# A change to a kernel

A Trainium2 kernel in raw Bass. Each change is traced through the code before it is run; then its result is given, and at the end why.

## The inputs

From the reference program:

~~~python
D_MODEL = 1024
BATCH = 1
SEQ = 256
DEPTH = 2
HEAD_DIM = 64
N_ATTN_HEADS = 8
N_KV_HEADS = 2
GQA_GROUP = N_ATTN_HEADS // N_KV_HEADS
ATTN_WIDTH = N_ATTN_HEADS * HEAD_DIM
KV_WIDTH = N_KV_HEADS * HEAD_DIM
ROPE_DIM = HEAD_DIM // 4
ROPE_THETA = 500000.0
DILATED_PATTERNS = ((128, 1), (512, 4), (2048, 16))
ATTN_BLOCK = 128
SSM_HEAD_DIM = 64
SSM_HEADS = 16
SSM_INNER = SSM_HEADS * SSM_HEAD_DIM
SSM_GROUPS = 2
D_STATE = 128
CONV_WIDTH = 4
CHUNK = 128
CONV_CH = SSM_INNER + 2 * SSM_GROUPS * D_STATE
MIX_WIDTH = ATTN_WIDTH + SSM_INNER
Q_END = ATTN_WIDTH
K_END = Q_END + KV_WIDTH
V_END = K_END + KV_WIDTH
Z_END = V_END + SSM_INNER
XBC_END = Z_END + CONV_CH
IN_PROJ = XBC_END + SSM_HEADS
FFN_HIDDEN = ((8 * D_MODEL + 3 * 256 - 1) // (3 * 256)) * 256
EPS = 1e-5
DEPTH_2 = 4
N_HEADS = D_MODEL // HEAD_DIM
D_FF = 2816
NORM_EPS = 1e-6
N_MIXERS = 3
REL_BUCKETS = 32
REL_MAX_DIST = 1024
QBLK = 128
A_KV_HEADS = 2
A_WINDOW = 128
B_KV_GROUPS = 4
CMP_LEN = 32
def setup_inputs(seed=0):
    out = dict(first_inputs(seed))
    for name, value in second_inputs(seed + 1).items():
        if name != "x":
            out[name + "_2"] = value
    return out
def setup_inputs(seed=0):
    import zlib
    import numpy as np
    out = dict(_drawn_inputs(seed))
    spreads = {}
    factors = {}
    for name, (base, spread) in spreads.items():
        noise = np.random.default_rng([zlib.crc32(name.encode()), seed]).standard_normal(out[name].shape)
        drawn = base * np.exp(spread * noise) if base else spread * noise
        out[name] = __import__('jax').numpy.asarray(drawn.astype(out[name].dtype))
    for name, factor in factors.items():
        out[name] = (out[name] * factor).astype(out[name].dtype)
    return out
~~~

## The kernel

This version passes the check below. Parts that the changes do not touch are left out, as marked.

~~~python
import math
from contextlib import ExitStack
import numpy as np
import concourse.bass as bass
from concourse import mybir
F32 = mybir.dt.float32
F32R = mybir.dt.float32r
I32 = mybir.dt.int32
ALU = mybir.AluOpType
ACT = mybir.ActivationFunctionType
AX_X = mybir.AxisListType.X
P = 128
# ... lines 13 to 96 left out
    def __init__(self, kind, block=0, layer=0, half=0, j=0):
        self.kind, self.block, self.layer, self.half, self.j = kind, block, layer, half, j
# ... lines 99 to 109 left out
KINDS = {
    "hybrid": (14, 20, 4, 4),
    "A": (5, 9, 8, 8),
    "B": (15, 19, 16, 8),
    "C": (12, 16, 8, 8),
}
DUPS = {"hybrid": 2, "A": 2, "B": 2, "C": 0}
# ... lines 117 to 121 left out
OUT_SLOTS = {"hybrid": 6, "A": 4, "B": 4, "C": 4}
def build_block(nc, T, out, stages):
    a = b = units = pairs = proj = gains = dups = outs = pre = post = 0
    for k, s in enumerate(stages):
# ... lines 126 to 130 left out
        post += s.kind in ("A", "B", "C") or (s.kind == "ffn" and s.block == 2)
# ... lines 132 to 136 left out
        else:
            n = KINDS[s.kind]
            proj, a, units, pairs = proj + n[0] - (4 if s.kind == "B" else 0), a + n[1], units + n[2], pairs + n[3]
# ... lines 140 to 143 left out
    with ctx:
# ... lines 145 to 182 left out
        probs = [ar(at, 768).rearrange("p (h c) -> p h c", h=2) for at in (15360, 16128, 6144)]
# ... lines 184 to 234 left out
        rden = sm(8).rearrange("p (b c) -> p b c", b=2)
# ... lines 236 to 269 left out
        score_ready, soft_ready, exp_ready, rden_ready, prob_ready = sem("score_ready"), sem("soft_ready"), sem("exp_ready"), sem("rden_ready"), sem("prob_ready")
# ... lines 271 to 290 left out
        def slot_sources(s, i):
            w_in = {"hybrid": "w_in", "A": "a_w_in_2", "B": "b_w_in_2", "C": "c_w_in_2"}[s.kind]
            w_out = {"hybrid": "w_out", "A": "a_w_out_2", "B": "b_w_out_2", "C": "c_w_out_2"}[s.kind]
            l = s.layer if s.kind == "hybrid" else s.j if s.kind == "A" else 0
# ... lines 295 to 297 left out
            if s.kind == "B" and B_SLOTS[min(i, 14)][0] == "w1":
# ... lines 299 to 301 left out
            if i < n_proj:
                c0, width = proj_columns(s, i)
                src = T[w_in][l].rearrange("(k p) n -> p k n", p=P)[:, :, c0:c0 + width]
# ... lines 305 to 308 left out
        def proj_columns(s, i):
# ... lines 310 to 313 left out
            if s.kind == "B":
# ... lines 315 to 317 left out
            if s.kind == "A":
# ... lines 319 to 322 left out
        def proj_no(s, i):
            return s.proj0 + i - (4 if s.kind == "B" and i > 7 else 0)
# ... lines 325 to 442 left out
        def pre_dve(dve, s):
# ... lines 444 to 451 left out
            if s.kind == "B":
# ... lines 453 to 548 left out
        def down_pe(lhs_hi, lhs_lo, w_hi, w_lo, start, stop):
            for t in range(NT):
                for c in range(2):
                    for i, (l, w) in enumerate(((lhs_hi, w_hi), (lhs_hi, w_lo), (lhs_lo, w_hi))):
# ... lines 553 to 574 left out
        def ffn_last_pe(pe, s):
            def bank_pe(pm, t, c, stop):
                w = slice(c * 512, (c + 1) * 512)
                for i, (l, r) in enumerate(((h_hi, hi_b), (h_hi, lo_b), (h_lo, hi_b))):
# ... lines 579 to 697 left out
        def mixer_sync(sp, s):
            if s.kind == "B":
# ... lines 700 to 703 left out
            for i in range(KINDS[s.kind][1]):
# ... lines 705 to 708 left out
                if s.kind == "B":
# ... lines 710 to 716 left out
        def proj_modes(s):
            return {"hybrid": [{"q": "f", "kv": "m", "xbc": "f"}.get(kind, "t") for kind, _ in HY_SLOTS], "A": "fmfff",
                    "B": [{"g": "t", "v": "t", "w1": "w"}.get(kind, "f") for kind, _ in B_SLOTS], "C": "fft" * 4}[s.kind]
        def proj_pe(pe, s, i):
# ... lines 721 to 737 left out
            for job in jobs:
                o0, c0, w = job[1:4]
                for kt in range(KT):
                    wh, wl = w_hi[:, kt, c0:c0 + w], w_lo[:, kt, c0:c0 + w]
# ... lines 742 to 756 left out
        def evacuate(eng, s, i, copy):
            n, p = s.a0 + i, proj_no(s, i)
            eng.wait_ge(a_used, n + 1)
            copy(gu[:, p % 2, :]).then_inc(proj_out[p % 2], 1)
        def scaled(out, bank, rows=slice(0, P)):
            n = out.shape[1]
            return nc.vector.tensor_tensor(out, bank.rearrange("p (u t) -> p u t", u=n),
                                           rb[rows, :].unsqueeze(1).broadcast_to([out.shape[0], n, SEQ]), ALU.mult)
        def by_token(out, bank, func=ACT.Copy, factor=None):
            for t in range(NT):
                ins = nc.scalar.activation(out[:, t, :], bank[:, t, :], func, scale=(rstdx if factor is None else factor)[:, t:t + 1])
            return ins
        def out_ready(pe, s, k):
            if s.kind == "hybrid" and k >= 4:
                pe.wait_ge(yturn_lo, 4 * s.layer + (k - 4) // 2 + 1)
            else:
                pe.wait_ge(o_lo, s.pair0 + k + 1)
        def last_out_pe(pe, s):
            r = OUT_SLOTS[s.kind] - 1
            n = s.a0 + KINDS[s.kind][0] + r
            def bank_pe(t, c, e):
                k = 2 * r + e
                l_hi, l_lo = oT_hi[:, k, t * P:(t + 1) * P], oT_lo[:, k, t * P:(t + 1) * P]
                w = slice(e * D + c * 512, e * D + (c + 1) * 512)
                for i, (l, w) in enumerate(((l_hi, hi_a[:, n % 2, w]), (l_hi, lo_a[:, n % 2, w]), (l_lo, hi_a[:, n % 2, w]))):
                    mm = nc.tensor.matmul(acc[:, 2 * t + c, :], l, w, start=False, stop=(e == 1 and i == 2))
                return mm
            pe.wait_ge(a_lo, n + 1)
            out_ready(pe, s, 2 * r)
            for t, c in ((0, 0), (0, 1), (1, 0)):
                bank_pe(t, c, 0)
            out_ready(pe, s, 2 * r + 1)
            for c in range(2):
                bank_pe(0, c, 1).then_inc(out_done, 1)
            bank_pe(1, 1, 0)
            bank_pe(1, 0, 1).then_inc(out_done, 1)
            bank_pe(1, 1, 1).then_inc(a_used, 1)
        def unit(s, w):
            if s.kind == "hybrid":
                g = 2 * w // (H1 // KV1)
                return w, 0, kT1[:, g, :], (v1, g * HD, g * HD), C("dilated").unsqueeze(1).broadcast_to([P, 2, 384])
            if s.kind == "A":
                g = 2 * w // 8
                return w, 0, kT2[:, g, :], (v2, g * HD, g * HD), bias[:, 2 * w:2 * w + 2, :]
            if s.kind == "B":
                u, br = w // 2, w % 2
                g = 2 * u // 4
                return u, br, kT2[:, 4 * br + g, :], (v2b, 256 * br + g * HD, 256 * br + g * HD), bias[:, 2 * u:2 * u + 2, :]
            return w, 0, kT2[:, w, :], (v2, 2 * w * HD, (2 * w + 1) * HD), bias[:, 2 * w:2 * w + 2, :]
        def n_units(s):
            return KINDS[s.kind][2]
        def soft_max_dve(dve, s, k):
            g = s.unit0 + k
            b, prob = g % 2, probs[g % 3]
            if s.kind == "A":
                nc.vector.tensor_tensor(prob[:, :, 128:256], prob[:, :, 128:256],
                                        C("window").unsqueeze(1).broadcast_to([P, 2, P]), ALU.add)
                dve.drain()
            n4 = nmax[:, b, :].rearrange("p (h t) -> p h t", h=2)
            for t, (c0, c1) in enumerate(((0, 128), (128, 384))):
                ins = nc.vector.tensor_reduce(n4[:, :, t:t + 1], prob[:, :, c0:c1], AX_X, ALU.max, negate=True)
            if s.kind == "A":
                dve.drain()
                sk = sinks[:, s.j, 2 * k:2 * k + 2].unsqueeze(2).broadcast_to([P, 2, 2])
                nk = nsinks[:, s.j, 2 * k:2 * k + 2].unsqueeze(2).broadcast_to([P, 2, 2])
                nc.vector.tensor_tensor(n4, n4, nk, ALU.min)
                dve.drain()
                ins = nc.vector.tensor_tensor(sarg[:, b, :].rearrange("p (h t) -> p h t", h=2), n4, sk, ALU.add)
            ins.then_inc(soft_ready, 1)
        def rden_dve(dve, s, w):
            g = s.unit0 + w
            b = g % 2
            dve.wait_ge(exp_ready, g + 1)
            if s.kind == "A":
                nc.vector.tensor_tensor(den[:, b, :], den[:, b, :], esink[:, b, :], ALU.add)
                dve.drain()
            ins = nc.vector.reciprocal(rden[:, b, :], den[:, b, :])
            if s.kind == "B":
                dve.drain()
                r4 = rden[:, b, :].rearrange("p (h t) -> p h t", h=2)
# ... lines 837 to 842 stand in the diff
                g = s.unit0 + w
                pool.wait_ge(rden_ready, g + 1)
                prob, r4 = probs[g % 3], rden[:, g % 2, :].rearrange("p (h t) -> p h t", h=2)
                for t, (c0, c1) in enumerate(((0, 128), (128, 384))):
                    ins = nc.gpsimd.tensor_tensor(prob[:, :, c0:c1], prob[:, :, c0:c1],
                                                  r4[:, :, t:t + 1].broadcast_to([P, 2, c1 - c0]), ALU.mult)
                ins.then_inc(prob_ready, 1)
        def dup_keys(act, kt, tiles):
            for c in tiles:
                src, dst = (slice(0, 64), slice(64, 128)) if c % 2 == 0 else (slice(64, 128), slice(0, 64))
                act.dma_start(kt[dst, c, :], kt[src, c, :]).then_inc(k_dup, 16)
        def half_keys(kt, c, bank):
            low, high = slice(0, 64), slice(64, 128)
            nc.vector.tensor_tensor(kt[low, c, :], bank[low, 0:256], rb[low, :], ALU.mult)
            return nc.vector.tensor_tensor(kt[high, c + 1, :], bank[high, 0:256], rb[high, :], ALU.mult)
        def evac_A(i):
            c = max(i - 1, 0)
            def q(bank):
                return scaled(qT2[:, 2 * c:2 * c + 2, :], bank)
            def kv(bank):
                half_keys(kT2, 0, bank)
                return token_values(v2[:, :, 0:128], bank)
            return kv if i == 1 else q
        def token_values(v, bank):
            for t in range(NT):
                ins = nc.vector.tensor_scalar(v[:, t, :], bank[:, 256 + t * P:256 + (t + 1) * P], rstdx[:, t:t + 1], None, ALU.mult)
            return ins
        def evac_C(i):
            r = i // 3
            def qk(bank):
                return scaled((qT2, kT2)[i % 3][:, 2 * r:2 * r + 2, :], bank)
            def v(bank):
                return by_token(v2[:, :, 256 * r:256 * r + 256], bank.rearrange("p (t d) -> p t d", t=2))
            return v if i % 3 == 2 else qk
        def scored(s, p):
            if s.kind == "hybrid":
                return p - 8 if 8 <= p < 12 else None
            if s.kind == "B":
                return p - 26 if 26 <= p < 42 else None
            w = p - 5 if s.kind == "A" else 2 * (p // 6) + p % 2 if p % 6 > 3 else -1
            return w if 0 <= w < n_units(s) else None
        def unit_slots(s, w):
            r = w // 2
            if s.kind == "hybrid":
                return (), (1,)
            if s.kind == "B":
                return (B_SLOTS.index(("q", w // 4)), B_SLOTS.index(("k", w % 2))), (13, 14)
            if s.kind == "A":
                return ((r + 1 if r else 0), 1), (1,)
            return (3 * r, 3 * r + 1), (3 * r + 2,)
        turn_flat = tp[:, :, :].rearrange("p b c -> p (b c)")[:, 0:768]
        def score_banks(s, w):
            late = w > last_early(s)
            if s.kind == "hybrid":
                return acc[:, 0, :], acc[:, 1, :]
            return (gu[:, 0, :], gu[:, 1, :]) if late else (acc[:, 2 * (w % 2), :], acc[:, 2 * (w % 2) + 1, :])
        def last_early(s):
            return {"A": 4, "B": 5}.get(s.kind, n_units(s) - 1)
        def woven_scores_pe(pe, s, w):
            g = s.unit0 + w
            u, _, kt, _, _ = unit(s, w)
            for i in unit_slots(s, w)[0]:
                proj_done(pe, proj_no(s, i))
            if DUPS[s.kind] and w == 0:
                pe.wait_ge(k_dup, 16 * (s.dup0 + DUPS[s.kind]))
            if s.kind == "B" and w == 1:
                pe.wait_ge(k_dup2, 32)
            if s.kind == "hybrid":
                pe.wait_ge(rope_dve, 3 * s.layer + 2 + w // 2)
                if w >= 1:
                    pe.wait_ge(soft_ready, g)
            elif w > last_early(s):
                proj_done(pe, proj_no(s, KINDS[s.kind][0] - 2))
                proj_done(pe, proj_no(s, KINDS[s.kind][0] - 1))
                pe.wait_ge(soft_ready, g)
            elif w >= 2:
                pe.wait_ge(soft_ready, g - 1)
            q = qT1 if s.kind == "hybrid" else qT2
            for hh in range(2):
                r = slice(64 * hh, 64 * hh + 64)
                bank = score_banks(s, w)[hh]
# ... lines 924 to 926 left out
        def woven_turn_pe(pe, s, w):
            g = s.unit0 + w
            pe.wait_ge(prob_ready, g + 1)
            if g >= 1:
                pe.wait_ge(pt_act, g)
            if s.kind == "B":
# ... lines 933 to 937 left out
            for hh in range(2):
                for t in range(NT):
                    nc.tensor.transpose(tp[:, 0, hh * 256 + t * P:hh * 256 + (t + 1) * P],
                                        probs[g % 3][:, hh, t * P:(t + 1) * P], ident)
            for hh in range(2):
                mm = nc.tensor.transpose(tp[:, 1, hh * P:(hh + 1) * P], probs[g % 3][:, hh, 256:384], ident)
            mm.then_inc(pt_whole, 1)
        def woven_values_pe(pe, s, w):
            g = s.unit0 + w
            pair = (w - 1, w) if s.kind == "B" else (w,)
# ... lines 948 to 950 left out
            for hh in range(2):
                bank = tp[slice(64 * hh, 64 * hh + 64), 1, :]
                for j in pair:
                    v, c = unit(s, j)[3][0], unit(s, j)[3][1 + hh]
                    probs_t = probT[:, (s.unit0 + j) % 2, :]
                    nc.tensor.matmul(bank[:, 256:512], v[:, 0, c:c + HD], probs_t[:, hh * 256:(hh + 1) * 256],
                                     start=(j == pair[0]), stop=False)
                    mm = nc.tensor.matmul(bank[:, 384:512], v[:, 1, c:c + HD], probs_t[:, 512 + hh * P:512 + (hh + 1) * P],
                                          start=False, stop=(s.kind != "B"))
            if s.kind == "B":
# ... lines 961 to 964 left out
        def middle_pe(pe, s, p):
            if scored(s, p - 3) is not None and s.kind != "B":
# ... lines 967 to 971 left out
        def end_pe(pe, s, p):
# ... lines 973 to 976 left out
            if s.kind == "B":
# ... lines 978 to 1048 left out
        def ac_act(act, s):
            evac = evac_A if s.kind == "A" else evac_C
# ... lines 1051 to 1053 left out
            for i in range(1, n_all):
                for h in range(2):
# ... lines 1056 to 1060 left out
                    if s.kind == "A" and p == 4:
# ... lines 1062 to 1077 left out
        def exp_act(act, s, w):
            g = s.unit0 + w
            b, prob = g % 2, probs[g % 3]
            act.wait_ge(soft_ready, g + 1)
            for hh in range(2):
                nc.scalar.activation(prob[:, hh, 0:128], prob[:, hh, 0:128], ACT.Exp,
                                     bias=nmax[:, b, 2 * hh:2 * hh + 1], accum_out=den[:, b, 2 * hh:2 * hh + 1])
                ins = nc.scalar.activation(prob[:, hh, 128:384], prob[:, hh, 128:384], ACT.Exp,
                                           bias=nmax[:, b, 2 * hh + 1:2 * hh + 2], accum_out=den[:, b, 2 * hh + 1:2 * hh + 2])
            if s.kind == "A":
                ins = nc.scalar.activation(esink[:, b, :], sarg[:, b, :], ACT.Exp)
            ins.then_inc(exp_ready, 1)
        def ac_dve(dve, s):
            evac = evac_A if s.kind == "A" else evac_C
# ... lines 1092 to 1094 left out
            for i in range(1, n_all):
                for h in range(2):
# ... lines 1097 to 1105 left out
                    if scored(s, p - 1) is not None:
                        if scored(s, p - 3) is not None:
                            dve.wait_ge(prob_ready, s.unit0 + scored(s, p - 3) + 1)
# ... lines 1109 to 1114 left out
        def woven_soft_dve(dve, s, w):
            g = s.unit0 + w
            b, prob = g % 2, probs[g % 3]
# ... lines 1118 to 1121 left out
            nc.vector.scalar_tensor_tensor(prob, scores, HD ** -0.5, unit(s, w)[4], ALU.mult, ALU.add)
# ... lines 1123 to 1226 left out
        def b_pe(pe, s):
            pre_pe(pe, s)
            for i in range(KINDS["B"][0]):
# ... lines 1230 to 1235 left out
            for p in range(30, 45):
# ... lines 1237 to 1242 left out
                if k % 2 == 0:
                    pe.wait_ge(a_lo, s.a0 + KINDS["B"][0] + k // 2 + 1)
# ... lines 1245 to 1308 left out
        def b_dve(dve, s):
# ... lines 1310 to 1313 left out
            for p in range(2, 48):
# ... lines 1315 to 1323 left out
                if scored(s, p - 1) is not None:
                    if scored(s, p - 3) is not None:
                        dve.wait_ge(prob_ready, s.unit0 + scored(s, p - 3) + 1)
# ... lines 1327 to 1598 left out
        def hybrid_dve(dve, s):
# ... lines 1600 to 1603 left out
            for i in range(1, KINDS[s.kind][1]):
                for h in range(2):
# ... lines 1606 to 1626 left out
                    if scored(s, p - 1) is not None:
                        if scored(s, p - 3) is not None:
                            dve.wait_ge(prob_ready, s.unit0 + scored(s, p - 3) + 1)
# ... lines 1630 to 1827 left out
            yield posb.bitcast(I32), T["positions"][0].partition_broadcast(P)
            for dst, name in ((dtb, "dt_bias"), (alog, "a_log"), (dskip, "d_skip"), (sinks, "a_sinks_2")):
                yield dst, T[name].partition_broadcast(P)
            yield rtab[0:NBUCKET, :], T["rel_bias_2"]
        LOADS, LATE_LOADS = 10, 7
        ROWS = (120, 80, 96, 96)
        def setup_pe(pe):
            pe.wait_ge(loaded, 16 * LOADS)
            for k, r in enumerate(ROWS):
                mm = nc.tensor.transpose(tp[:, 0, k * P:k * P + r], rows[0:r, k, :], ident[0:r, 0:r])
            mm.then_inc(cols_ps, 1)
        def bias_row_pe(pe):
            pe.wait_ge(late_loaded, 16 * LATE_LOADS)
            nc.tensor.matmul(tp[0:NH, 1, 0:384], rtab[0:NBUCKET, :], C("bucket", NBUCKET), start=True, stop=True).then_inc(rows_ps, 1)
        def setup_dve_(dve):
            nc.vector.memset(mhalf, -0.5)
            nc.vector.memset(ones, 1.0)
            dve.wait_ge(loaded, 16 * LOADS)
            dve.wait_ge(cols_ps, 1)
            for k, r in enumerate(ROWS):
                ins = nc.vector.tensor_copy(cols[:, k, 0:r], tp[:, 0, k * P:k * P + r])
            ins.then_inc(setup_dve, 1)
            lo_slot_a(dve, 0)
        def angles_dve(dve):
            dve.wait_ge(late_loaded, 16 * LATE_LOADS)
            posf, ang = setup_t[:, 0, :], setup_t[:, 1, :]
            nc.vector.tensor_copy(posf, posb.bitcast(I32))
            nc.vector.tensor_scalar(nsinks, sinks, -1.0, None, ALU.mult)
            dve.drain()
            nc.vector.tensor_scalar(ang, posf, C("invf"), None, ALU.mult)
            dve.drain()
            two_pi = (6.28125, 0.0019340515136719, 1.2556659146e-6)
            nc.vector.tensor_scalar(setup_t[:, 3, :], ang, math.pi / 2, None, ALU.add)
            nc.vector.tensor_copy(setup_t[:, 2, :], ang)
            dve.drain()
            arg, turns_ = setup_t[:, 2:4, :], setup_t[:, 4:6, :]
            magic = 1.5 * 2.0 ** 23
            nc.vector.tensor_scalar(turns_, arg, 1.0 / (2 * math.pi), magic, ALU.mult, ALU.add)
            dve.drain()
            nc.vector.tensor_scalar(turns_, turns_, magic, None, ALU.subtract)
            dve.drain()
            for part in two_pi:
                nc.vector.scalar_tensor_tensor(arg, turns_, -part, arg, ALU.mult, ALU.add)
                dve.drain()
            nc.vector.tensor_scalar(arg, arg, 3.1415925, -3.1415925, ALU.min, ALU.max).then_inc(angles, 1)
        def bias_row_dve(dve):
            dve.wait_ge(rows_ps, 1)
            nc.vector.tensor_tensor(bias_row[0:NH, :], tp[0:NH, 1, 0:384], C("future", NH), ALU.add).then_inc(bias_row_ready, 1)
        def angles_act(act):
            act.wait_ge(angles, 1)
            nc.scalar.activation(sin, setup_t[:, 2, :], ACT.Sin)
            nc.scalar.activation(cos, setup_t[:, 3, :], ACT.Sin).then_inc(setup_act, 1)
            act.wait_ge(late_loaded, 16 * LATE_LOADS)
            nc.scalar.activation(apos, alog, ACT.Exp)
        block = ctx.enter_context(nc.Block())
        @block.sync
        def _(sp):
            for dst, src in setup_loads():
                sp.dma_start(dst, src).then_inc(loaded, 16)
            for s in stages:
                {"ffn": ffn_sync, "final": final_sync}.get(s.kind, mixer_sync)(sp, s)
            for t in range(NT):
                sp.wait_ge(x_ready[t], 2 * len(stages))
            sp.dma_start(out[0].rearrange("(t p) d -> p t d", p=P), x[:, :, :]).then_inc(stored, 16)
            sp.wait_ge(stored, 16)
        @block.gpsimd
        def _(pool):
            for s in stages:
                if s.kind == "final":
                    pool.wait_ge(final_sq, 2)
                    rsqrt_pool(pool, rstdy, 0, ssx, EPS1).then_inc(rstdf_ready, 1)
                    continue
                pre_pool(pool, s)
                if s.k == 0:
                    pool.wait_ge(bias_row_ready, 1)
                    pool.dma_start(scratch, bias_row[0:NH, :]).then_inc(scratch_out, 16)
                    pool.wait_ge(scratch_out, 16)
                if s.k == 1:
                    for h in range(0, NH, 4):
                        src = bass.AP(scratch.tensor, h * 384, [[384, 4], [0, P], [1, 384]])
# ... lines 1908 to 1914 stand in the diff
                        o = slice(4 + 2 * c, 6 + 2 * c)
                        nc.gpsimd.tensor_scalar(ms[:, o], ssg[:, 2 * c:2 * c + 2], float(SSM_GROUPS) / SSM_INNER, EPS1, ALU.mult, ALU.add)
                        pool.drain()
                        nc.gpsimd.tensor_tensor(rstd[:, o], ms[:, o], mhalf[:, 0:2], ALU.pow).then_inc(rstd_ready, 1)
                if added_norm(s):
                    post_pool(pool, s)
        @block.scalar
        def _(act):
            for s in stages:
                {"ffn": ffn_act, "final": final_act, "hybrid": hybrid_act, "B": b_act}.get(s.kind, ac_act)(act, s)
        @block.vector
        def _(dve):
            setup_dve_(dve)
            for s in stages:
                {"ffn": ffn_dve, "final": final_dve, "hybrid": hybrid_dve, "B": b_dve}.get(s.kind, ac_dve)(dve, s)
        @block.tensor
        def _(pe):
            setup_pe(pe)
            for s in stages:
                if s.kind == "final":
                    pe.wait_ge(scratch_in, 48)
                    continue
                {"ffn": ffn_pe, "hybrid": hybrid_pe, "B": b_pe}.get(s.kind, ac_pe)(pe, s)
NAMES = ("x", "positions", "norm_mix", "w_in", "conv_w", "conv_b", "dt_bias", "a_log", "d_skip", "ssm_norm", "w_out",
         "norm_ffn", "w_gate", "w_up", "w_down", "final_norm", "rel_bias_2", "norm_g_2", "ffn_w_in_2", "ffn_w_out_2",
         "a_w_in_2", "a_w_out_2", "a_sinks_2", "b_w_in_2", "b_w_out_2", "b_cmp_pos_2", "b_cmp_w1_2", "b_cmp_w2_2",
         "c_w_in_2", "c_w_out_2")
def kernel(**inputs):
    import concourse.bacc as bacc
    from concourse.bass_utils import run_bass_kernel_spmd
    nc = bacc.Bacc("TRN2", target_bir_lowering=False, num_devices=1)
    arrays = {f"in_{n}": np.ascontiguousarray(inputs[n]) for n in NAMES}
    arrays["in_constants"] = constants()
    T = {n[3:]: nc.dram_tensor(n, a.shape, mybir.dt.from_np(a.dtype), kind="ExternalInput").ap() for n, a in arrays.items()}
    out = nc.dram_tensor("out", (1, SEQ, D), F32, kind="ExternalOutput").ap()
    build_block(nc, T, out, plan_stages())
    return run_bass_kernel_spmd(nc, [arrays], core_ids=[0]).results[0]["out"]
~~~

## The check

Each version is built for the chip and then run in the instruction-level simulator with its race detector on. The run must end, and the outputs must be finite and agree with the reference within bounds. A version can fail by a data race, a semaphore race, a deadlock, NaN or inf, wrong values, a read of memory that it has not written, or a refusal by the build. The simulator fills memory that was never written with NaN and refuses most reads of bytes that still belong to an earlier tile.

## Change 1, to the kernel above

~~~diff
--- before.py
+++ after.py
@@ -837,6 +837,15 @@
                 u, br = w // 2, w % 2
                 gt = gates.rearrange("p t (h c) -> p h t c", c=3)[:, 2 * u:2 * u + 2, :, 1 + br]
                 ins = nc.vector.tensor_tensor(r4, r4, gt, ALU.mult)
+            if s.kind in ("A", "B"):
+                dve.drain()
+                prob = probs[g % 3]
+                for hh in range(2):
+                    for t, (c0, c1) in enumerate(((0, 128), (128, 384))):
+                        ins = nc.vector.tensor_scalar(prob[:, hh, c0:c1], prob[:, hh, c0:c1], rden[:, b, 2 * hh + t:2 * hh + t + 1],
+                                                      None, ALU.mult)
+                ins.then_inc(prob_ready, 1)
+                return
             ins.then_inc(rden_ready, 1)
         def normalise_pool(pool, s):
             for w in range(n_units(s)):
@@ -1908,7 +1917,8 @@
                         pool.dma_start(spread[h:h + 4], src).then_inc(spread_out, 16)
                     pool.wait_ge(spread_out, 64)
                 if s.kind in KINDS:
-                    normalise_pool(pool, s)
+                    if s.kind not in ("A", "B"):
+                        normalise_pool(pool, s)
                 if s.kind == "hybrid":
                     for c in range(NT):
                         pool.wait_ge(ssm_sq, 2 * s.layer + c + 1)
~~~

### Trace

1. Hunks.
   - Hunk 1, in `rden_dve`: for kinds "A" and "B" a drain is added. Four VectorE `tensor_scalar` multiplies follow, over `probs[g % 3]` with scalar `rden[:, b, 2 * hh + t:...]`. The last one increments `prob_ready`, then `return` skips `ins.then_inc(rden_ready, 1)`.
   - Hunk 2, in the gpsimd block: `normalise_pool` now runs only for kinds in KINDS other than "A" and "B", so for "hybrid" and "C". Semaphores touched: `rden_ready`, `prob_ready`. Buffers: three `probs`, `rden`.

2. Are the new operands legal? `probs` come from `ar(...)` viewed as [P, 2, 384], and `rden` from `sm(8)` viewed as [P, 2, 4]. Nothing is added to memory. A [P, 1] scalar operand is a form VectorE takes, and column `2 * hh + t` stays within 0..3. It is the same (h, t) order as `r4 = ...rearrange("p (h t) -> p h t", h=2)`, and the slices 0:128 and 128:384 match those of `normalise_pool`. Values agree with the old product.

3. Is `rden` complete before it is read as a scalar? The Trainium skill warns that a per-partition scalar read straight after its VectorE producer can be stale. Here the producer is `reciprocal` for A, or the `gt` multiply for B. The added `dve.drain()` stands between it and the first `tensor_scalar`, which closes this.

4. Are the probabilities ready, and is PE held off? `dve.wait_ge(exp_ready, g + 1)` precedes the work, and `exp_act` increments `exp_ready` at its last activation for the unit. PE transposes only after `pe.wait_ge(prob_ready, g + 1)`, and the increment sits on the last of the four in-order multiplies. The access moved from GpSimd to VectorE keeps both of its edges.

5. Could VectorE wait on its own later increment of `prob_ready`? `ac_dve` has `dve.wait_ge(prob_ready, s.unit0 + scored(s, p - 3) + 1)`. Before the change that value came from GpSimd, which needed `rden_ready` at `g + 1` from VectorE's own `rden_dve` for that unit. So `rden_dve` for that unit already stands ahead of the wait in VectorE's stream, and the order is unchanged.

6. Does `prob_ready` still count units? It rises once per unit: from VectorE for A and B, from GpSimd for hybrid and C. The increments are one per `g`, so PE's `g + 1` keeps its meaning as long as each stage's producer runs.

7. Does `rden_ready` still count units? In the code before, it rose once per unit of every mixer. The remaining wait is `pool.wait_ge(rden_ready, g + 1)` with `g = s.unit0 + w`. In `build_block`, `units + n[2]` accumulates over all mixer kinds, A and B included, and `s.unit0` is used as a running base (`pe.wait_ge(soft_ready, g)`, `probs[g % 3]`). Nothing in the diff changes `unit0`.

8. Numbers. The assignment of `unit0` and `plan_stages` are left out. The inputs give DEPTH = 2 for the hybrid program, and DEPTH_2 = 4 with N_MIXERS = 3 for the second; `s.j` indexes several A layers. The natural order is hybrid, hybrid, A, B, C, A.
   - Hybrid: g = 0..7, `rden_ready` goes to 8, and GpSimd waits for 1..8. Met.
   - A: g = 8..15. B: g = 16..31. No `rden_ready` increment in either; it stays at 8.
   - C, first trip: g = 32, and the wait needs 33. VectorE's `rden_dve` for C w = 0 raises it to 9. All eight C units could bring it to 16 at most.
   
   The wait for 33 is never met.

9. What follows on the other engines? GpSimd stops before its first C multiply, so `prob_ready` stays at 32. PE in `woven_turn_pe` waits for 33, and VectorE stops at its `prob_ready` wait for that unit. No printed line adds to `rden_ready` elsewhere. Another order would escape only if every hybrid and C stage came before every A and B stage. A hybrid after A would stick the same way.

10. Could a race come sooner, in stage A or B? GpSimd no longer touches `probs` or `rden` there, and steps 3 to 5 order VectorE's accesses. GpSimd may reach `post_pool` earlier; its waits are not printed, and nothing shown makes it depend on `normalise_pool`.

11. Weighing: operands, values and local ordering hold. The increments that `return` skips leave `rden_ready` 24 short of a cumulative threshold, on every schedule. The forecast is a hang at the first unit of mixer C.

Verdict before the run: it deadlocks (chance of passing: 4 in 100).

### Result

The version deadlocked.

~~~text
DeadlockException: Deadlock detected!
simulate(): machine quiescent with 27 timeline(s) still parked — deadlock:
  core 0 I-14485: parked on SemWait { wait: SyncWait { sync_type: semaphore, id: 160, ant_name: Some("prob_ready"), wait_mode: sem_ge_imm, wait_value: Some(33), wait_reg: None }, receive_overhead_ns: 12 }
  core 0 I-1473: parked on SemWait { wait: SyncWait { sync_type: semaphore, id: 159, ant_name: Some("rden_ready"), wait_mode: sem_ge_imm, wait_value: Some(33), wait_reg: None }, receive_overhead_ns: 35 }
  core 0 I-3631: parked on SemWait { wait: SyncWait { sync_type: semaphore, id: 161, ant_name: Some("pt_whole"), wait_mode: sem_ge_imm, wait_value: Some(33), wait_reg: None }, receive_overhead_ns: 8 }
[cut]
~~~

## Trying a fix

Steps 7 and 8 found it: `return` skips the 24 `rden_ready` increments of A and B. The cut message shows GpSimd's wait for `rden_ready` 33 (I-1473); the waits for `prob_ready` 33 (I-14485) and `pt_whole` 33 (I-3631) follow from it.

~~~diff
--- before.py
+++ after.py
@@ -838,4 +838,5 @@
                 gt = gates.rearrange("p t (h c) -> p h t c", c=3)[:, 2 * u:2 * u + 2, :, 1 + br]
                 ins = nc.vector.tensor_tensor(r4, r4, gt, ALU.mult)
+            ins.then_inc(rden_ready, 1)
             if s.kind in ("A", "B"):
                 dve.drain()
@@ -846,6 +847,4 @@
                                                       None, ALU.mult)
                 ins.then_inc(prob_ready, 1)
-                return
-            ins.then_inc(rden_ready, 1)
         def normalise_pool(pool, s):
             for w in range(n_units(s)):
~~~

The reciprocal, or B's gate multiply, again raises `rden_ready` once per unit, so it stands at 32 before C and C's first unit makes 33. Every increment still comes from VectorE in order. The multiplies stay on VectorE and raise `prob_ready`. The remaining risk is a race the deadlock hid, likely only where GpSimd runs further ahead in left-out `post_pool` or `pre_pool` lines. Chance of passing: 86 in 100.

The patched version passed the check.

The run confirms that the count and the moved multiplies pass together; it was not run on a chip. The patch cures the fault and gives up no part of the change; no other printed place needs mending. "the 24 `rden_ready` increments of A and B" are those of the A and B stages ahead of C, and a later A would skip 8 more. That figure, like the 32, rests on the left-out stage order.

## Why change 1 failed

The rule comes from the code: a wait built on a running base needs every stage that advances the base ahead of it to raise the semaphore by as much. `unit0` counts every mixer's units, and before the change `rden_dve` ended in `ins.then_inc(rden_ready, 1)` for every kind. A chip would hang as well: the Trainium skill lists an unsatisfiable semaphore wait among the causes of a kernel hang.

The trace in hindsight. The forecast was right. Steps 7 and 8 decided it.

One clause of step 9 is false on the printed code: VectorE does not stop in C at the `prob_ready` wait that step 5 quotes. For C, `scored` gives a unit only where `p % 6 > 3`, so `scored(s, p - 1)` and `scored(s, p - 3)` are never both set, and that wait does not run there. The forecast did not rest on it: GpSimd and PE park regardless.

Step 8 rested on a guessed stage order, since `plan_stages` is left out; the message fits it. Its figure of 9 after C's first unit is not shown by the message, which prints no count, and where VectorE parks is not shown either. Step 10's doubt about an earlier race is settled for the simulator: the patched version, which leaves GpSimd out of A and B in the same way, ran to the end and passed.

To carry over. When a change stops some stages from raising a semaphore, check whether a later stage still waits on that semaphore with a threshold that counts those stages' units.
